# A change to a kernel

A Trainium2 kernel in raw Bass. Each change is traced through the code before it is run; then its result is given, and at the end why.

## The inputs

From the reference program:

~~~python
D_MODEL = 1024
BATCH = 1
SEQ = 256
DEPTH = 1
DEC_BATCH = 8
DEC_SEQ = 8
PAST_LEN = 2048
PAGE_SIZE = 128
MIX_WIDTH = D_MODEL
POOL_WIDTH = MIX_WIDTH // 2
GMLP_WIDTH = MIX_WIDTH - POOL_WIDTH
POOL_WINDOWS = (2, 4, 8, 16)
N_POOL_GROUPS = len(POOL_WINDOWS)
POOL_GROUP = POOL_WIDTH // N_POOL_GROUPS
POOL_HIST = max(POOL_WINDOWS) - 1
CHUNK = 128
N_GMLP_HEADS = 4
GMLP_HEAD = GMLP_WIDTH // N_GMLP_HEADS
IN_WIDTH = POOL_WIDTH + 2 * GMLP_WIDTH
N_EXPERT_GROUPS = 4
EXPERTS_PER_GROUP = 8
N_EXPERTS = N_EXPERT_GROUPS * EXPERTS_PER_GROUP
TOP_K_INNER = 2
D_EXPERT = D_MODEL // 2
PLE_DIM = 256
EPS = 1e-6
kernel_name = 'hybrid_pool_gmlp_hmoe_decode_step'
_drawn_inputs = setup_inputs
def setup_inputs(seed: int = 0) -> dict:
    key = jax.random.key(seed)
    ks = jax.random.split(key, 32)
    f = jnp.float32
    nrm = lambda k, shape, s: jax.random.normal(k, shape, f) * s
    gain = lambda k, shape: 1.0 + 0.05 * jax.random.normal(k, shape, f)
    return {
        'x_prompt': nrm(ks[0], (BATCH, SEQ, D_MODEL), 1.0),
        'x_sample': nrm(ks[1], (DEC_BATCH, DEC_SEQ, D_MODEL), 1.0),
        'state_pool': nrm(ks[2], (DEPTH, DEC_BATCH, POOL_HIST, POOL_WIDTH), 0.5),
        'p_prompt': nrm(ks[3], (DEPTH, BATCH, SEQ, PLE_DIM), 1.0),
        'p_sample': nrm(ks[4], (DEPTH, DEC_BATCH, DEC_SEQ, PLE_DIM), 1.0),
        'g_mix': gain(ks[5], (DEPTH, D_MODEL)),
        'w_in': nrm(ks[6], (DEPTH, D_MODEL, IN_WIDTH), D_MODEL ** -0.5),
        'w_pool': nrm(ks[7], (DEPTH, N_POOL_GROUPS, POOL_GROUP, POOL_GROUP), POOL_GROUP ** -0.5),
        'pool_scale': gain(ks[8], (DEPTH, POOL_WIDTH)),
        'g_v': gain(ks[9], (DEPTH, GMLP_WIDTH)),
        'b_v': nrm(ks[10], (DEPTH, GMLP_WIDTH), 0.02),
        'w_spatial': nrm(ks[11], (DEPTH, N_GMLP_HEADS, CHUNK, CHUNK), CHUNK ** -0.5),
        'b_spatial': gain(ks[12], (DEPTH, N_GMLP_HEADS, CHUNK)),
        'w_out': nrm(ks[13], (DEPTH, MIX_WIDTH, D_MODEL), MIX_WIDTH ** -0.5),
        'g_ffn': gain(ks[14], (DEPTH, D_MODEL)),
        'w_rg': nrm(ks[15], (DEPTH, D_MODEL, N_EXPERT_GROUPS), D_MODEL ** -0.5),
        'b_rg': nrm(ks[16], (DEPTH, N_EXPERT_GROUPS), 0.01),
        'w_re': nrm(ks[17], (DEPTH, D_MODEL, N_EXPERTS), D_MODEL ** -0.5),
        'b_re': nrm(ks[18], (DEPTH, N_EXPERTS), 0.01),
        'w_eg': nrm(ks[19], (DEPTH, N_EXPERTS, D_MODEL, D_EXPERT), D_MODEL ** -0.5),
        'w_eu': nrm(ks[20], (DEPTH, N_EXPERTS, D_MODEL, D_EXPERT), D_MODEL ** -0.5),
        'w_ed': nrm(ks[21], (DEPTH, N_EXPERTS, D_EXPERT, D_MODEL), D_EXPERT ** -0.5),
        'w_ple': nrm(ks[22], (DEPTH, PLE_DIM, D_MODEL), PLE_DIM ** -0.5),
        'g_ple': gain(ks[23], (DEPTH, D_MODEL)),
        'w_ple_gate': nrm(ks[24], (DEPTH, D_MODEL, D_MODEL), D_MODEL ** -0.5),
        'g_final': gain(ks[25], (D_MODEL,)),
    }
def setup_inputs(seed=0):
    import zlib
    import numpy as np
    out = dict(_drawn_inputs(seed))
    spreads = {}
    factors = {'b_v': 2.726, 'b_rg': 4.766, 'b_re': 5.126, 'g_ple': 7.73}
    for name, (base, spread) in spreads.items():
        noise = np.random.default_rng([zlib.crc32(name.encode()), seed]).standard_normal(out[name].shape)
        drawn = base * np.exp(spread * noise) if base else spread * noise
        out[name] = __import__('jax').numpy.asarray(drawn.astype(out[name].dtype))
    for name, factor in factors.items():
        out[name] = (out[name] * factor).astype(out[name].dtype)
    return out
~~~

## The kernel

This version passes the check below. Parts that the changes do not touch are left out, as marked.

~~~python
from contextlib import ExitStack
import numpy as np
import concourse.bass as bass
from concourse import mybir
from concourse.alu_op_type import AluOpType as ALU
ACT = mybir.ActivationFunctionType
AX = mybir.AxisListType
F32 = mybir.dt.float32
F32R = mybir.dt.float32r
BF16 = mybir.dt.bfloat16
I32 = mybir.dt.int32
U32 = mybir.dt.uint32
P = 128
D = 1024
KC = D // P
SEQ, DEC_B, DEC_L = 256, 8, 8
NS = DEC_B * DEC_L
NT = SEQ + NS
TILES = 3
ROWS = [P, P, NS]
W = 512
NG = 4
# ... lines 23 to 25 left out
EXT = EXT_S + DEC_B * EXT_B
# ... lines 27 to 31 left out
PASSES = -(-NT // SLOTS)
HALF = 64
PAIRS = NE // 2
RING = 6
BLOCK = 512
MBLOCKS = 8
UBLOCKS = 4
SBLOCKS = 3
SPLIT = SBLOCKS * BLOCK
UNITS = 12
# ... lines 42 to 45 left out
def need(eng, sem, value):
    if not (isinstance(value, int) and value <= 0):
        eng.wait_ge(sem, value)
def chain(eng, sem):
    count = [0]
    def link(ins):
        count[0] += 1
        ins.then_inc(sem, 1)
        eng.wait_ge(sem, count[0])
    return link
def build(nc, x_prompt, x_sample, state_pool, p_prompt, p_sample, g_mix, w_in, w_pool, pool_scale,
# ... lines 57 to 60 left out
    with ctx:
        ctx.enter_context(nc.allow_non_contiguous_dma(reason="small transposed weights"))
        def sem(name):
            return ctx.enter_context(nc.semaphore(name))
        hn_rows = nc.dram_tensor("hn_rows", (NT, D), F32, kind="Internal").ap()
        moe_rows = nc.dram_tensor("moe_rows", (2 * NT, D), F32, kind="Internal").ap()
# ... lines 67 to 71 left out
        w_in_v = w_in[0].rearrange("(p k) n -> p k n", k=KC)
        w_out_v = w_out[0].rearrange("(k p) n -> p k n", p=P)
        w_gate_v = w_ple_gate[0].rearrange("(p k) n -> p (k n)", k=KC)
        def sb(name, shape, dt=F32, stack=ctx):
            return stack.enter_context(nc.sbuf_tensor(name, shape, dt))
        ring = sb("ring", [P, RING, MBLOCKS * BLOCK])
        h = sb("h", [P, TILES, D])
        ple = sb("ple", [P, TILES, D])
        w_ple_sb = sb("w_ple_sb", [P, 2, D])
        xg = sb("xg", [2 * SLOTS, D])
# ... lines 82 to 93 left out
        with ExitStack() as mixer:
            def sa(name, shape, dt=F32):
                return sb(name, shape, dt, mixer)
            perm = sa("perm", [P, TILES, KC, P])
            nT = sa("nT", [P, KC, TILES * P])
            mixT = sa("mixT", [P, KC, NT])
            vt = sa("vt", [P, TILES, W])
            g_row = sa("g_row", [P, D])
            wsT = sa("wsT", [P, NG, P])
            rt = sa("rt", [P, KC, NG + NE])
            cols = sa("cols", [P, 4 + 4 * 16 + 16 + 6 * TILES + 2 * TILES])
            rows = sa("rows", [1, P + NG * P + NG * NS])
# ... lines 106 to 110 left out
        with ExitStack() as experts:
            hi = sb("hi", [P, HI_RING, SPLIT], F32R, experts)
            lo = sb("lo", [P, LO_RING, SPLIT], F32R, experts)
            xr = sb("xr", [P, KC, 2, 2, HALF], F32R, experts)
# ... lines 115 to 119 left out
            yc = sb("yc", [SLOTS, D], F32, experts)
            yo = sb("yo", [SLOTS, D], F32, experts)
        p_tok = mixT[:, 0:3, 0:PLE]
        pT = ple[:, 2, D - 2 * TILES * P:D].rearrange("p (k t) -> p k t", k=2)
        small_w = ring[:, 5, 0:2 * D]
        gv_row, bv_row = ring[:, 5, 2 * D:2 * D + W], ring[:, 5, 2 * D + W:3 * D]
        wsp = small_w[:, 0:W].rearrange("p (h s) -> p h s", h=NG)
        hist = small_w[0:DEC_B * HIST, W:2 * W]
        wpl = small_w[:, 2 * W:3 * W].rearrange("p (g d) -> p g d", g=NG)
        bd_raw, bd = (small_w[0:NS, a:a + NG * NS].rearrange("p (h t) -> p h t", h=NG)
                      for a in (3 * W, 3 * W + NG * NS))
# ... lines 131 to 137 left out
        bss = rows[0:1, P + NG * P:P + NG * (P + NS)]
        lgT = mixT[:, :, :].rearrange("p a b -> p (a b)")[0:NG + NE, 0:TILES * P]
        hp_out = perm[0:HIST, 0].rearrange("p a b -> p (a b)")[:, 0:W]
        a_new = perm[:, 0, NG:KC, 0:NS]
        hs_out = perm[0:NS, 1].rearrange("p a b -> p (a b)")[:, 0:W]
        junk = win[:, :, :, :].rearrange("p a g n -> p (a g n)")[:, 0:TILES * D].rearrange(
            "p (t d) -> p t d", t=TILES)
        zp = ext[:, :, HIST:EXT_S]
        zs = ext[:, :, EXT_S:EXT].rearrange("p g (b n) -> p g b n", b=DEC_B)
# ... lines 147 to 171 left out
        s_g, m_1, m_t, e_2 = (take_t(1) for _ in range(4))
        pen = take_t(NG)
        taken[0] += taken[0] % 2
        before, ones_b = low_ones[:, 0, :], low_ones[:, 1, :]
        tok_f = cols[:, 68:68 + 2 * TILES].rearrange("p (t c) -> p t c", t=TILES)
        ps = ctx.enter_context(nc.psum_tensor("ps", [P, 8, 512], F32))
# ... lines 178 to 183 stand in the diff
        gvb_in, bd_in = sem("gvb_in"), sem("bd_in")
        ple_in, last_in = sem("w_ple_in"), sem("last_half_in")
        raw_in = [sem(f"raw_in{s}") for s in range(RING)]
        ident_s, const_s, pool_c = sem("ident_ready"), sem("consts_ready"), sem("pool_chain")
        ws_masked, bd_ready = sem("ws_masked"), sem("bd_ready")
        vec_c, pass_c = sem("vector_chain"), sem("pass_chain")
        sq, ms, rt_s = sem("squares_summed"), sem("mean_squares"), sem("roots")
        normed, nT_s, nT_f = sem("rows_normed"), sem("normed_transposed"), sem("transposes_copied")
        pT_s, pT_f, ple_s, ple_f = sem("p_transposed"), sem("pT_copied"), sem("ple_done"), sem("ple_copied")
        ht_s, set_s, hist_f, wsp_f = sem("hist_in_transposed"), sem("setup_transposed"), sem("hist_copied"), sem("wsT_copied")
        a_s, a_f, v_s, v_f, u_s, u_f = (sem(n) for n in (
            "a_done", "a_copied", "v_done", "v_gelu", "u_done", "u_gelu"))
        v_ms, v_rt, v_n, v_out = sem("v_variance"), sem("v_root"), sem("v_normed"), sem("v_stored")
        hst_s, hst_f, hst_out = sem("hist_transposed"), sem("hist_rows_copied"), sem("hist_stored")
        pooled, pl_s, pl_f = sem("pooled"), sem("pool_mixed"), sem("pool_scaled")
        sp_s, sp_f, wo_s, h_s = sem("spatial_done"), sem("gated"), sem("w_out_done"), sem("h_ready")
# ... lines 200 to 207 left out
        turns = sem("pool_turns")
        pass_done, scattered, experts_done = sem("pass_done"), sem("all_scattered"), sem("experts_done")
        hi_ready, lo_ready, unit_done = sem("hi_ready"), sem("lo_ready"), sem("unit_done")
        gu_copied, t_done, silu_done, h_step, hr_ready = (sem(n) for n in (
            "gate_up_copied", "gate_up_transposed", "silu_done", "hidden_step", "hidden_ready"))
        y_copied, y_added, y_scat = sem("y_copied"), sem("y_added"), sem("y_scattered")
# ... lines 214 to 220 stand in the diff
        tr2, cp2, gt_s, sig_s, h3_s, y_s, out_s = (sem(n) for n in (
            "transposed2", "copied2", "gate_done", "sigmoid_done", "h_final", "y_ready", "y_stored"))
        block = ctx.enter_context(nc.Block())
        def over_pass(eng, one_pass):
            one_pass(0)
            eng.wait_ge(most_r, 1)
            busiest = eng.value_load(most[0:1, 0:1], min_val=0, max_val=NT)
            with eng.If(busiest > SLOTS):
                with eng.Fori(1, PASSES) as q:
                    with eng.If(busiest > q * SLOTS):
                        one_pass(q)
            return busiest
        def over_rounds(eng, q, step):
            step(q * ROUNDS, 0, q, True, False)
            with eng.Fori(1, PAIRS) as i:
                step(q * ROUNDS + i, i, q, False, False)
            step(q * ROUNDS + PAIRS, PAIRS, q, False, True)
        def has(u, first, last):
            down_b = u // 2 == 2
            return down_b if last else not (first and down_b)
        def counted(u, first, last):
# ... lines 242 to 248 stand in the diff
        def _(sp):
            for t, r in enumerate(ROWS):
                sp.dma_start(h[0:r, t, :], x_rows[t]).then_inc(x_in[t], 16)
                if t == 0:
                    sp.dma_start(g_row[:, :], g_mix.partition_broadcast(P).rearrange(
                        "q o d -> q (o d)")).then_inc(g_row_in, 16)
            for slot, part in enumerate((0, 2, 1)):
                sp.dma_start(ring[:, slot, :].rearrange("p (k n) -> p k n", k=KC),
                             w_in_v[:, :, part * W:(part + 1) * W]).then_inc(raw_in[slot], 16)
                if slot == 0:
# ... lines 259 to 261 left out
                    sp.dma_start(wsp, w_spatial[0].rearrange("h t s -> t h s")).then_inc(setup_in, 16)
            for s in range(2):
                sp.dma_start(ring[:, 3 + s, :].rearrange("p (k n) -> p k n", k=4),
# ... lines 265 to 269 left out
            expert_w = [w_eg[0].rearrange("e (p k) n -> e p (k n)", k=KC),
                        w_eu[0].rearrange("e (p k) n -> e p (k n)", k=KC),
                        w_ed[0].rearrange("e (p j) n -> e p (j n)", j=4)]
            def load_round(n, i, q, first, last):
                for slot in range(RING):
                    if has(2 * slot, first, last):
                        sp.wait_ge(wo_s, 3)
                        sp.wait_ge(unit_done, (n - 1) * UNITS + 2 * slot + 2)
                        kind, of_b = ((0, 0), (1, 0), (2, -1), (0, 1), (1, 1), (2, 0))[slot]
                        src = expert_w[kind][bass.ds(i * 2 + of_b, 1), :, :].rearrange("o p n -> (o p) n")
                        if last:
                            cut = UBLOCKS * BLOCK
                            sp.dma_start(ring[:, slot, 0:cut], src[:, 0:cut]).then_inc(raw_in[slot], 16)
                            sp.dma_start(ring[:, slot, cut:], src[:, cut:]).then_inc(last_in, 16)
                        else:
                            sp.dma_start(ring[:, slot, :], src).then_inc(raw_in[slot], 16)
            def store_mixer():
                sp.wait_ge(hst_f, 2)
# ... lines 288 to 293 left out
                sp.dma_start(new_vchunk[0].rearrange("b l w -> (b l) w"), vt[0:NS, 2, :]).then_inc(v_out, 16)
            def store_hn():
                for t, r in enumerate(ROWS):
                    sp.wait_ge(normed, 3 + t + 1)
                    sp.dma_start(hn_rows[t * P:t * P + r, :],
# ... lines 299 to 305 stand in the diff
                    if slot == 1:
                        store_mixer()
                store_hn()
            def one_pass(q):
                def step(n, i, q, first, last):
                    (first_round if isinstance(n, int) and n == 0 else load_round)(n, i, q, first, last)
# ... lines 312 to 316 left out
            for s in range(2):
                sp.wait_ge(unit_done, UNITS * (PAIRS - 1) + 2 * (3 + s) + 2)
                sp.dma_start(ring[:, 3 + s, :], w_gate_v[:, 4 * D * s:4 * D * (s + 1)]).then_inc(gate_in, 16)
            sp.wait_ge(unit_done, UNITS * PAIRS)
            for c, g in enumerate((g_ple, g_final.rearrange("(o d) -> o d", o=1))):
                sp.dma_start(ring[:, 5, c * D:(c + 1) * D], g.partition_broadcast(P).rearrange(
                    "q o d -> q (o d)")).then_inc(gl_in, 16)
            sp.wait_ge(y_scat, 16 * NE)
# ... lines 325 to 331 stand in the diff
            sp.wait_ge(out_s, 16 * TILES)
            sp.wait_ge(hst_out, 32)
            sp.wait_ge(hist_kept, 16)
            sp.wait_ge(v_out, 16)
        @block.gpsimd
        def _(pool):
# ... lines 338 to 341 left out
            link(nc.gpsimd.memset(bd_raw, 0.0))
            for b in range(DEC_B):
                pool.dma_start(bd_raw[DEC_L * b:DEC_L * (b + 1), :, DEC_L * b:DEC_L * (b + 1)],
                               w_spatial[0].rearrange("h t s -> t h s")[0:DEC_L, :, 0:DEC_L]).then_inc(bd_in, 16)
# ... lines 346 to 358 left out
            pool.wait_ge(wsp_f, 2)
            nc.gpsimd.affine_select(out=bd, in_=bd, compare_op=ALU.is_ge, fill=0.0, base=0,
                                    pattern=[[0, NG], [1, NS]], channel_multiplier=-1).then_inc(bd_ready, 1)
            pool.wait_ge(row_in_s, 16)
            nc.gpsimd.tensor_copy(
                bss.rearrange("p (h b l) -> p h b l", h=NG, b=DEC_B),
                bsp[:, :, 0:DEC_L].unsqueeze(2).to_broadcast([1, NG, DEC_B, DEC_L])).then_inc(bd_ready, 1)
# ... lines 366 to 368 left out
            pool.wait_ge(pooled, NG + 1)
# ... lines 370 to 376 left out
            nc.gpsimd.affine_select(out=before, in_=ones_b, compare_op=ALU.is_gt, fill=0.0, base=0,
# ... lines 378 to 381 left out
            def gather(x, i):
# ... lines 383 to 388 left out
                for e in range(2):
                    nc.gpsimd.indirect_dma_start(
                        xg[e * SLOTS:(e + 1) * SLOTS, :], None, hn_rows,
                        bass.IndirectOffsetOnAxis(cur[:, e:e + 1].bitcast(U32), 0),
                        bounds_check=NT - 1, oob_is_err=False).then_inc(x_gath, 16)
            def scatter(x, i):
# ... lines 395 to 400 left out
                nc.gpsimd.indirect_dma_start(
                    moe_rows, bass.IndirectOffsetOnAxis(cur[:, 2:3].bitcast(U32), 0), yo[:, :], None,
                    bounds_check=2 * NT - 1, oob_is_err=False).then_inc(y_scat, 16)
            def step(n, i, q, first, last):
                if first:
# ... lines 406 to 409 left out
                if not first:
# ... lines 411 to 437 left out
        def _(pe):
            mm = nc.tensor.matmul
            def tr(out, in_):
                k = in_.shape[0]
                return nc.tensor.transpose(out, in_, ident[0:k, 0:k])
            pe.wait_ge(ident_s, 1)
            def transposes(t, r, bank, m):
                for k in range(KC):
                    last = tr(ps[:, bank + k // 4, (k % 4) * P:(k % 4) * P + m], perm[0:m, t, k, :])
                return last
            for t, r in enumerate(ROWS):
# ... lines 449 to 451 left out
                transposes(t, r, 4 + 2 * (t % 2), r).then_inc(nT_s, 1)
            w_a, w_v, w_u = (ring[:, s, :].rearrange("p (k n) -> p k n", k=KC) for s in range(3))
            pe.wait_ge(nT_f, 3)
            pe.wait_ge(raw_in[0], 16)
            for g in range(NG):
                for k in range(KC):
                    last = mm(ps[:, 4 + g, 0:NT], w_a[:, k, g * P:(g + 1) * P], nT[:, k, 0:NT],
                              start=k == 0, stop=k == KC - 1)
                last.then_inc(a_s, 1)
            pe.wait_ge(p_in, 16 * TILES)
            for t, r in enumerate(ROWS):
                for k in range(2):
                    n = 2 * t + k
                    last = tr(ps[:, n // 4, (n % 4) * P:(n % 4) * P + r],
                              p_tok[0:r, t, :].rearrange("p (q k) -> p k q", k=2)[:, k, :])
            last.then_inc(pT_s, 1)
            pe.wait_ge(setup_in, 32)
            for g in range(NG):
# ... lines 470 to 476 stand in the diff
            pe.wait_ge(hist_f, 1)
            for t, r in enumerate(ROWS):
                for k in range(KC):
                    last = mm(ps[0:r, t, :], nT[:, k, t * P:t * P + r], w_v[:, k, :],
                              start=k == 0, stop=k == KC - 1)
                last.then_inc(v_s, 1)
            pe.wait_ge(raw_in[2], 16)
            pe.wait_ge(wsp_f, 1)
            for g in range(NG):
                if g:
                    pe.wait_ge(a_f, g)
                for k in range(KC):
# ... lines 489 to 506 stand in the diff
            pe.wait_ge(const_s, 3)
            pe.wait_ge(row_in_s, 16)
            pe.wait_ge(u_f, 1)
            for g in range(NG):
                for c in range(2):
                    out = ps[:, g // 2, (g % 2) * SEQ + c * P:(g % 2) * SEQ + (c + 1) * P]
                    mm(out, vt[:, c, g * P:(g + 1) * P], wsT[:, g, :], start=True, stop=False)
                    mm(out, ones, bsp[:, g, :], start=False, stop=True)
                out = ps[:, 3, g * NS:(g + 1) * NS]
# ... lines 516 to 542 stand in the diff
                    last = mm(ps[0:NG + NE, LOGITS, t * P:t * P + r], rt[:, k, :], nT[:, k, t * P:t * P + r],
                              start=k == 0, stop=k == KC - 1)
                last.then_inc(lgT_s, 1)
            w_out_product(0, P)
            w_out_product(1, P)
            turn_hn(0, P)
            w_out_product(2, NS)
# ... lines 550 to 553 left out
            turn_hn(2, NS)
            logits(2, NS)
            pe.wait_ge(lgT_f, 1)
            for t in range(TILES):
                last = tr(ps[:, LOGIT_ROWS, t * (NG + NE):(t + 1) * (NG + NE)], lgT[:, t * P:(t + 1) * P])
            last.then_inc(lg_s, 1)
            def ple_product(n):
                t, half = n // 2, n % 2
# ... lines 562 to 565 left out
                for k in range(2):
                    done = mm(ps[0:ROWS[t], ple_bank[n], :], pT[:, k, t * P:t * P + ROWS[t]],
                              w_ple_sb[:, k, half * BLOCK:(half + 1) * BLOCK], start=k == 0, stop=k == 1)
# ... lines 569 to 572 left out
            for t in range(TILES):
                for c in range(t + 1):
                    mm(ps[:, PLACES, t * NE:(t + 1) * NE], before if c == t else ones_b, memb[:, c, :],
                       start=c == 0, stop=c == t)
            for c in range(TILES):
                last = mm(ps[:, PLACES, TILES * NE:(TILES + 1) * NE], ones_b, memb[:, c, :],
                          start=c == 0, stop=c == TILES - 1)
            last.then_inc(pos_s, 1)
            def pick_slots(q, n):
                bank, experts_n = ((FIRST_IDX, 2), (IDX, NE))[n]
                pe.wait_ge(sel_r, 2 * q + n + 1)
                for e in range(experts_n):
                    for t in range(TILES):
                        last = mm(ps[0:SLOTS, bank, 3 * e:3 * e + 3], sel[:, t, :, e], tok[:, t, :],
                                  start=t == 0, stop=t == TILES - 1)
                last.then_inc(idx_s, 1)
            def turn_x(x):
                pe.wait_ge(x_gath, (x + 1) * 32)
                for k in range(KC):
                    last = tr(p_x[:, k // 4, (k % 4) * P:(k % 4) * P + 2 * SLOTS],
                              xg[:, k * P:(k + 1) * P])
                last.then_inc(x_done, 1)
            def multiply(n, u, first, last):
                pe.wait_ge(lo_ready, n * UNITS + u + 1)
                slot, e, down = u // 2, u // 6, u % 6 >= 4
                for b in range(UBLOCKS):
# ... lines 599 to 607 left out
                    cut = slice(b * BLOCK, (b + 1) * BLOCK)
                    if b < SBLOCKS:
                        mm(out, parts, hi[:, u % HI_RING, cut], start=begin, stop=False)
                        done = mm(out, parts, lo[:, u % LO_RING, cut], start=False, stop=end)
                    else:
                        done = mm(out, z, ring[:, slot, blk * BLOCK:(blk + 1) * BLOCK],
                                  start=begin, stop=end)
                done.then_inc(unit_done, counted(u, first, last))
            def turn_hidden(x):
# ... lines 617 to 620 left out
                for c in range(2):
                    for j in range(4):
                        done = mm(p_t[:, c, j, :], gu[:, c, j, :], fold[:, :], start=True, stop=True)
                done.then_inc(t_done, 1)
            def step(n, i, q, first, last):
# ... lines 626 to 628 left out
                for u in range(UNITS):
                    if not has(u, first, last):
                        continue
                    if u == 4:
                        pe.wait_ge(hr_ready, x)
                        pe.wait_ge(y_added, x - 1)
                    if u == 10:
                        turn_x(n + 1)
                        pe.wait_ge(hr_ready, x + 1)
                        need(pe, y_added, x)
# ... lines 639 to 645 stand in the diff
            def one_pass(q):
                pick_slots(q, 0)
                if isinstance(q, int):
                    for n in (1, 2, 3):
                        ple_product(n)
                pe.wait_ge(most_r, 1)
# ... lines 652 to 664 left out
            for t, r in enumerate(ROWS):
                pe.wait_ge(cp2, t + 1)
                for half in range(2):
                    for k in range(KC):
                        w = ring[:, 3 + k // 4, (k % 4) * D + half * BLOCK:(k % 4) * D + (half + 1) * BLOCK]
                        last = mm(ps[0:r, 2 * t + half, :], nT[:, k, t * P:t * P + r], w,
                                  start=k == 0, stop=k == KC - 1)
                    last.then_inc(gt_s, 1)
                    if half == 0 and t < TILES - 1:
                        turn_rows(t + 1, ROWS[t + 1])
        @block.scalar
        def _(act):
            acti = nc.scalar.activation
            def norm(t, r, col, s_sq, s_ms, s_rt, base):
                acti(junk[0:r, t, :], h[0:r, t, :], ACT.Square,
                     accum_out=stat[0:r, col, t:t + 1]).then_inc(s_sq, 1)
                act.wait_ge(s_ms, base + t + 1)
                acti(stat[0:r, col + 2, t:t + 1], stat[0:r, col + 1, t:t + 1], ACT.Sqrt).then_inc(s_rt, 1)
# ... lines 683 to 686 left out
            act.dma_start(wpl, w_pool[0].rearrange("g c d -> c g d")).then_inc(wpl_in, 16)
            act.dma_start(bsp, b_spatial).then_inc(row_in_s, 16)
            act.dma_start(b_col[0:NG, :], b_rg.rearrange("o n -> n o")).then_inc(b_in, 16)
            act.dma_start(b_col[NG:NG + NE, :], b_re.rearrange("o n -> n o")).then_inc(b_in, 16)
            act.dma_start(gv_row, g_v.partition_broadcast(P).rearrange("q o d -> q (o d)")).then_inc(gvb_in, 16)
            act.dma_start(bv_row, b_v.partition_broadcast(P).rearrange("q o d -> q (o d)")).then_inc(gvb_in, 16)
            act.dma_start(rt[:, :, 0:NG], w_rg[0].rearrange("(p k) n -> p k n", k=KC)).then_inc(small_in, 16)
            act.dma_start(rt[:, :, NG:NG + NE], w_re[0].rearrange("(p k) n -> p k n", k=KC)).then_inc(small_in, 16)
# ... lines 695 to 700 stand in the diff
            act.wait_ge(v_ms, 3)
            acti(stat[:, 6, :], stat[:, 5, :], ACT.Sqrt).then_inc(v_rt, 1)
            for g in range(NG):
                act.wait_ge(u_s, g + 1)
# ... lines 705 to 712 stand in the diff
                acti(mixT[:, g, :], ps[:, 4 + g, 0:NT], ACT.Copy, scale=psc[:, g:g + 1]).then_inc(pl_f, 1)
            for t, r in enumerate(ROWS):
                act.wait_ge(h_s, t + 1)
                norm(t, r, 8, sq, ms, rt_s, 3)
            act.wait_ge(ex_in, 1)
            acti(grp_w[:, :, :], grp_x[:, :, :], ACT.Exp).then_inc(ge_s, 1)
            act.wait_ge(ex2_in, 1)
            acti(e_2[:, :, :], m_t[:, :, :], ACT.Exp).then_inc(e2_s, 1)
            def copy_ple(n):
                t, half = n // 2, n % 2
                act.wait_ge(ple_s, n + 1)
                acti(ple[0:ROWS[t], t, half * BLOCK:(half + 1) * BLOCK], ps[0:ROWS[t], ple_bank[n], :],
                     ACT.Copy).then_inc(ple_f, 1)
            def high_x(n):
                act.wait_ge(x_done, n + 1)
                for e in range(2):
                    last = acti(xr[:, :, e, 0, 0:SLOTS],
                                p_x.rearrange("p b (k s) -> p (b k) s", s=P)[:, :, e * SLOTS:(e + 1) * SLOTS],
                                ACT.Copy)
                last.then_inc(xhi_done, 1)
            def copy_y(x, units):
                act.wait_ge(unit_done, units)
                need(act, y_added, x)
                acti(yc[:, :].rearrange("p (b n) -> p b n", b=2), p_y[HALF:HALF + SLOTS, :, :],
                     ACT.Copy).then_inc(y_copied, 1)
            def high_w(n, i, q, u, first, last):
# ... lines 739 to 743 left out
                off = (u % 2) * UBLOCKS * BLOCK
                acti(hi[:, u % HI_RING, :], ring[:, u // 2, off:off + SPLIT],
                     ACT.Copy).then_inc(hi_ready, counted(u, first, last))
            def copy_gu(n, x, u):
                c = (u % 6) // 2
                act.wait_ge(unit_done, n * UNITS + u + 1)
                if c == 0:
                    need(act, t_done, x)
                acti(gu[:, c, :, :].rearrange("p j q -> p q j"),
                     p_gu[:, c, :].rearrange("p (q j) -> p q j", j=4), ACT.Copy).then_inc(gu_copied, 1)
            def silu(x):
                act.wait_ge(t_done, x + 1)
                need(act, hr_ready, x)
                acti(sg[:, :, :], p_t[:, 0], ACT.Silu).then_inc(silu_done, 1)
            def step(n, i, q, first, last):
                x = (q * PAIRS + i) * 2
                def high(*units):
                    for u in units:
# ... lines 762 to 767 stand in the diff
                    high(0)
                    copy_ple(0)
                    high(1)
                    for m in (1, 2, 3):
                        copy_ple(m)
# ... lines 773 to 776 left out
                    high(2)
                elif not last:
                    high_x(n)
                    high(0, 1, 2)
                if not first:
                    copy_y(x - 2, (n - 1) * UNITS + 12)
                if not last:
# ... lines 784 to 789 stand in the diff
                    high(6, 7)
                    copy_gu(n, x, 3)
                    high(8, 9)
                if not first:
                    copy_y(x - 1, n * UNITS + 6)
                if not last:
                    high(10)
                    silu(x)
                    high(11)
# ... lines 799 to 805 left out
            for t, r in enumerate(ROWS):
                act.wait_ge(scale2, t + 1)
                sig = (mixT[0:r, :, :].rearrange("p a b -> p (a b)") if t != 1 else win_flat[0:r, :])[:, 0:D]
                for half in range(2):
                    act.wait_ge(gt_s, 2 * t + half + 1)
                    acti(sig[:, half * BLOCK:(half + 1) * BLOCK], ps[0:r, 2 * t + half, :], ACT.Sigmoid,
                         scale=stat[0:r, 3, t:t + 1]).then_inc(sig_s, 1)
                acti(stat[0:1, 13, t:t + 1], stat[0:1, 14, t:t + 1], ACT.Sqrt)
                act.wait_ge(h3_s, 2 * t + 2)
                acti(ext_flat[0:r, 0:D], h[0:r, t, :], ACT.Square,
                     accum_out=stat[0:r, 8, t:t + 1]).then_inc(sq2, 1)
                act.wait_ge(ms2, 3 + t + 1)
                acti(stat[0:r, 10, t:t + 1], stat[0:r, 9, t:t + 1], ACT.Sqrt).then_inc(rt2, 1)
        @block.vector
        def _(dve):
            V = nc.vector
            link = chain(dve, vec_c)
            def mean_square(t, r, col, s_sq, s_ms, base):
                dve.wait_ge(s_sq, base + t + 1)
                V.tensor_scalar(stat[0:r, col + 1, t:t + 1], stat[0:r, col, t:t + 1], 1.0 / D, EPS,
                                ALU.mult, ALU.add).then_inc(s_ms, 1)
            def norm_rows(t, r, col, s_sq, s_ms, s_rt, base, gain, out, done):
# ... lines 828 to 831 left out
                if out is None:
                    out = perm[0:r, t].rearrange("p k q -> p q k")
                    src = src.rearrange("p (q k) -> p q k", k=KC)
                    g = g.rearrange("p (q k) -> p q k", k=KC)
                V.scalar_tensor_tensor(out=out, in0=src, scalar=stat[0:r, col + 3, t:t + 1], in1=g,
                                       op0=ALU.mult, op1=ALU.mult).then_inc(done, 1)
            def copy_turned(t, m, bank):
                V.tensor_copy(nT[:, :, t * P:t * P + m],
                              ps[:, bank:bank + 2, :].rearrange("p b (k s) -> p (b k) s", s=P)[:, :, 0:m]
                              ).then_inc(nT_f, 1)
# ... lines 842 to 846 left out
            for t, r in enumerate(ROWS):
                dve.wait_ge(nT_s, t + 1)
                copy_turned(t, r, 4 + 2 * (t % 2))
# ... lines 850 to 854 left out
            for g in range(NG):
                dve.wait_ge(a_s, g + 1)
                V.tensor_copy(zp[:, g, :], ps[:, 4 + g, 0:SEQ])
                V.tensor_copy(a_new[:, g, :], ps[:, 4 + g, SEQ:NT])
                V.tensor_copy(zs[:, g, :, HIST:EXT_B],
                              ps[:, 4 + g, SEQ:NT].rearrange("p (b l) -> p b l", b=DEC_B)).then_inc(a_f, 1)
# ... lines 861 to 867 left out
            for g in range(NG):
                last = V.tensor_copy(zs[:, g, :, 0:HIST],
                                     ps[:, 2, g * P:g * P + DEC_B * HIST].rearrange("p (b r) -> p b r", b=DEC_B))
# ... lines 871 to 873 left out
            for w in range(NG):
                d, dst = 1 << w, win[:, w % 2]
                a = 2 * d - 1
                link(V.tensor_tensor(dst[:, w:NG, a:EXT], src[:, w:NG, a:EXT], src[:, w:NG, a - d:EXT - d],
                                     ALU.add))
                src = dst
            for g in range(NG):
                s = win[:, g % 2, g, :]
                V.scalar_tensor_tensor(out=mixT[:, g, 0:SEQ], in0=s[:, HIST:EXT_S], scalar=1.0 / (2 << g),
                                       in1=zp[:, g, :], op0=ALU.mult, op1=ALU.subtract)
                link(V.scalar_tensor_tensor(
                    out=mixT[:, g, SEQ:NT].rearrange("p (b l) -> p b l", b=DEC_B),
                    in0=s[:, EXT_S:EXT].rearrange("p (b n) -> p b n", b=DEC_B)[:, :, HIST:EXT_B],
                    scalar=1.0 / (2 << g), in1=zs[:, g, :, HIST:EXT_B], op0=ALU.mult, op1=ALU.subtract))
                link(V.tensor_tensor(mixT[:, g, 0:16], s[:, HIST:HIST + 16], inv_n[:, g, :], ALU.mult))
                V.tensor_tensor(mixT[:, g, 0:16], mixT[:, g, 0:16], zp[:, g, 0:16],
                                ALU.subtract).then_inc(pooled, 1)
            for t, r in enumerate(ROWS):
# ... lines 892 to 894 left out
                V.tensor_scalar(stat[0:r, 5, t:t + 1], mv[0:r, t, 1:2], EPS, None, ALU.add).then_inc(v_ms, 1)
# ... lines 896 to 898 left out
            for t, r in enumerate(ROWS):
# ... lines 900 to 902 left out
                V.tensor_tensor(vt[0:r, t, :], vt[0:r, t, :], bv_row[0:r], ALU.add).then_inc(v_n, 1)
            dve.wait_ge(hst_s, 1)
            V.tensor_copy(hp_out, ps[0:HIST, 7, :]).then_inc(hst_f, 1)
            V.tensor_copy(hs_out, ps[0:NS, 2, :]).then_inc(hst_f, 1)
            V.tensor_scalar(stat[:, 15, :], stat[:, 15, :], 1.0, None, ALU.mult).then_inc(pooled, 1)
            dve.wait_ge(sp_s, 1)
            dve.wait_ge(u_f, NG)
            V.tensor_tensor(mixT[:, NG:KC, 0:SEQ], mixT[:, NG:KC, 0:SEQ],
                            ps[:, 0:2, :].rearrange("p b (g s) -> p (b g) s", g=2), ALU.mult).then_inc(sp_f, 1)
            V.tensor_tensor(mixT[:, NG:KC, SEQ:NT], mixT[:, NG:KC, SEQ:NT],
                            ps[:, 3, 0:NG * NS].rearrange("p (g s) -> p g s", g=NG), ALU.mult).then_inc(sp_f, 1)
            dve.wait_ge(hst_out, 32)
            dve.wait_ge(g_row_in, 32)
            for t, r in enumerate(ROWS):
# ... lines 917 to 930 stand in the diff
                            ALU.add).then_inc(lgT_f, 1)
            def bc(a, n):
                return a.to_broadcast([P, TILES, n])
            def groups(a):
                return a.rearrange("p t (g e) -> p t g e", g=NG)
# ... lines 936 to 951 left out
            link(V.tensor_scalar(pen, pen, -1.0, BIG, ALU.add, ALU.mult))
            for t in range(TILES):
                last = V.tensor_tensor(groups(em)[:, t], groups(le)[:, t],
                                       pen[:, t, :].unsqueeze(2).to_broadcast([P, NG, NE // NG]), ALU.add)
# ... lines 956 to 966 left out
            link(V.tensor_tensor(memb, oh1, oh2, ALU.add))
            V.memset(memb[NS:P, 2, :], 0.0).then_inc(memb_s, 1)
            dve.wait_ge(memb_s, 1)
            link(V.tensor_scalar(tmp, memb, -NOWHERE, NOWHERE, ALU.mult, ALU.add))
            link(V.tensor_copy(tok[:, :, 2:3], top_n[:, :, 1:2]))
            dve.wait_ge(pos_s, 1)
            link(V.tensor_tensor(place[:, :, :], tmp,
                                 ps[:, PLACES, 0:TILES * NE].rearrange("p (t e) -> p t e", t=TILES), ALU.add))
# ... lines 975 to 980 left out
            def first_slots(q, step):
# ... lines 982 to 986 left out
                step(V.tensor_scalar(r_a[:, 0:2], out[:, :, 0], float(EMPTY), None, ALU.add))
                V.tensor_tensor(row_in[:, 0:2], r_a[:, 0:2], out[:, :, 1], ALU.add).then_inc(rows_r, 1)
            def all_slots(q, step):
# ... lines 990 to 992 left out
                step(V.tensor_scalar(r_a, out[:, :, 0], float(EMPTY), None, ALU.add))
                step(V.tensor_tensor(r_a, r_a, out[:, :, 1], ALU.add))
                step(V.tensor_tensor(r_b, out[:, :, 2], e_row[0:SLOTS, :], ALU.is_equal))
                V.tensor_copy(row_in[:, 0:NE], r_a)
                V.scalar_tensor_tensor(out=row_out[:, 0:NE], in0=r_b, scalar=float(NT), in1=r_a,
                                       op0=ALU.mult, op1=ALU.add).then_inc(rows_r, 1)
# ... lines 999 to 1003 left out
            link(V.tensor_reduce(s_g, grp_w, AX.X, ALU.add))
            dve.wait_ge(e2_s, 1)
            link(V.tensor_scalar(m_1, e_2, 1.0, None, ALU.add))
# ... lines 1007 to 1009 left out
            def low_x(x):
                dve.wait_ge(xhi_done, x + 1)
                src = p_x.rearrange("p b (k s) -> p (b k) s", s=P)
                for e in range(2):
# ... lines 1014 to 1016 left out
                    last = V.tensor_copy(xz[:, :, e, 0:SLOTS], src[:, UBLOCKS - 1:KC:UBLOCKS, cut])
                last.then_inc(xr_ready, 1)
            def add_y(x):
                dve.wait_ge(y_copied, x + 1)
                need(dve, y_scat, x * 16)
                V.tensor_tensor(yo[:, :].rearrange("p (b n) -> p b n", b=2), p_y[0:SLOTS, :, :],
                                yc[:, :].rearrange("p (b n) -> p b n", b=2), ALU.add).then_inc(y_added, 1)
            steps = [link]
            def low_w(n, u, first, last):
                dve.wait_ge(hi_ready, n * UNITS + u + 1)
                wait_for_buffer(dve, n, u, last, LO_RING)
                off = (u % 2) * UBLOCKS * BLOCK
                V.tensor_tensor(lo[:, u % LO_RING, :], ring[:, u // 2, off:off + SPLIT],
                                hi[:, u % HI_RING, :].bitcast(F32),
                                ALU.subtract).then_inc(lo_ready, counted(u, first, last))
            def hidden(x, units):
                dve.wait_ge(silu_done, x + 1)
                need(dve, unit_done, units)
# ... lines 1035 to 1040 left out
            def step(n, i, q, first, last):
                x = (q * PAIRS + i) * 2
                def low(*units):
                    for u in units:
                        low_w(n, u, first, last)
                if isinstance(n, int) and n == 0:
                    dve.wait_ge(v_out, 16)
                    dve.wait_ge(wo_s, 3)
                    low(0, 1)
                    low_x(0)
                    choose(NE)
                    low(2)
                elif not last:
                    low_x(q * PAIRS + i)
                    low(0, 1)
# ... lines 1056 to 1061 stand in the diff
                    low(3)
                if first:
# ... lines 1064 to 1070 stand in the diff
                    add_y(x - 1)
                if not last:
                    low(10)
                    hidden(x, n * UNITS + 6)
                    low(11)
            def one_pass(q):
                if not isinstance(q, int):
# ... lines 1078 to 1082 left out
                        dve.wait_ge(pass_c, (q - 1) * each + count[0])
                    step_q(V.tensor_scalar(place[:, :, :], place[:, :, :], float(-SLOTS), None, ALU.add))
                    first_slots(q, step_q)
                    steps[0] = step_q
                over_rounds(dve, q, step)
            over_pass(dve, one_pass)
# ... lines 1089 to 1096 stand in the diff
                    dve.wait_ge(h2_s, 2 * t + c + 1)
                V.tensor_tensor(perm[0:r, t].rearrange("p k q -> p q k"),
                                h[0:r, t, :].rearrange("p (q k) -> p q k", k=KC),
                                ring[0:r, 5, 0:D].rearrange("p (q k) -> p q k", k=KC), ALU.mult).then_inc(nrm2, 1)
                mean_square(t, r, 0, sq2, ms2, 0)
                dve.wait_ge(rt2, t + 1)
# ... lines 1103 to 1106 left out
            for t, r in enumerate(ROWS):
                sig = (mixT[0:r, :, :].rearrange("p a b -> p (a b)") if t != 1 else win_flat[0:r, :])[:, 0:D]
                for half in range(2):
                    cut = slice(half * BLOCK, (half + 1) * BLOCK)
                    dve.wait_ge(sig_s, 2 * t + half + 1)
                    link(V.tensor_tensor(ple[0:r, t, cut], ple[0:r, t, cut], sig[:, cut], ALU.mult))
                    V.tensor_tensor(h[0:r, t, cut], h[0:r, t, cut], ple[0:r, t, cut], ALU.add).then_inc(h3_s, 1)
                norm_rows(t, r, 8, sq2, ms2, rt2, 3, ring[:, 5, D:2 * D], ple[0:r, t, :], y_s)
# ... lines 1115 to 1117 left out
_OUTS = [(1, SEQ, D), (DEC_B, DEC_L, D), (1, 1, HIST, W), (1, DEC_B, HIST, W), (1, DEC_B, DEC_L, W)]
# ... lines 1119 to 1133 left out
~~~

## The check

Each version is built for the chip and then run in the instruction-level simulator with its race detector on. The run must end, and the outputs must be finite and agree with the reference within bounds. A version can fail by a data race, a semaphore race, a deadlock, NaN or inf, wrong values, a read of memory that it has not written, or a refusal by the build. The simulator fills memory that was never written with NaN and refuses most reads of bytes that still belong to an earlier tile.

## Change 1, to the kernel above

~~~diff
--- before.py
+++ after.py
@@ -178,6 +178,7 @@
         p_gu, p_t, p_y, p_x = ps[:, 0:2, :], ps[:, 2, :], ps[:, 3:5, :], ps[:, 5:7, :]
         IDX, FIRST_IDX, LOGITS, LOGIT_ROWS, PLACES = 7, 4, 6, 7, 5
         p_t = p_t[:, 0:2 * 4 * SLOTS].rearrange("p (g j s) -> p g j s", g=2, j=4)
+        h_bank, hn_bank = (4, 2, 0), (6, 4, 2)
         x_in = [sem(f"x_in{t}") for t in range(TILES)]
         g_row_in, p_in, small_in, row_in_s = sem("g_row_in"), sem("p_in"), sem("small_in"), sem("bias_in")
         setup_in, wpl_in = sem("setup_in"), sem("w_pool_in")
@@ -214,7 +215,7 @@
         cur_in, cur_out, x_gath = sem("gather_rows_set"), sem("scatter_rows_set"), sem("x_gathered")
         x_done, xhi_done, xr_ready = sem("x_transposed"), sem("x_high"), sem("x_ready")
         scale2 = sem("gate_scale")
-        moe_in = [sem(f"moe_in{t}") for t in range(TILES)]
+        moe_in = [[sem(f"moe_in{t}_{c}") for c in range(2)] for t in range(TILES)]
         gate_in, gl_in = sem("gate_in"), sem("last_gains_in")
         h2_s, sq2, ms2, rt2, nrm2 = (sem(n) for n in (
             "moe_added", "squares2", "mean_squares2", "roots2", "rows_gained"))
@@ -242,7 +243,8 @@
             return {(True, False, 3): 3, (False, True, 4): 5, (False, True, 5): 7}.get((first, last, u), 1)
         def wait_for_buffer(eng, n, u, last, size):
             if last:
-                eng.wait_ge(unit_done, n * UNITS + u - 3 - size)
+                before = u + (UNITS - 1 - u) // size * size
+                eng.wait_ge(unit_done, (n - 1) * UNITS + before + 1)
             elif not (isinstance(n, int) and n * UNITS + u < size):
                 eng.wait_ge(unit_done, n * UNITS + u - size + 1)
         @block.sync
@@ -299,7 +301,7 @@
                                  perm[0:r, t].rearrange("p k q -> p (k q)")).then_inc(hn_out, 16)
             def first_round(n, i, q, first, last):
                 for slot, tenant, count, kind, e in ((0, a_s, NG, 0, 0), (1, v_s, TILES, 1, 0),
-                                                     (5, pl_s, NG, 2, 0), (3, wo_s, TILES, 0, 1),
+                                                     (5, sp_s, 1, 2, 0), (3, wo_s, TILES, 0, 1),
                                                      (4, wo_s, TILES, 1, 1)):
                     sp.wait_ge(tenant, count)
                     sp.dma_start(ring[:, slot, :], expert_w[kind][e]).then_inc(raw_in[slot], 16)
@@ -325,7 +327,7 @@
             for t, r in enumerate(ROWS):
                 for c in range(2):
                     sp.dma_start(ring[0:r, c, t * D:(t + 1) * D],
-                                 moe_rows[c * NT + t * P:c * NT + t * P + r, :]).then_inc(moe_in[t], 16)
+                                 moe_rows[c * NT + t * P:c * NT + t * P + r, :]).then_inc(moe_in[t][c], 16)
             for t, r in enumerate(ROWS):
                 sp.wait_ge(y_s, t + 1)
                 sp.dma_start(y_rows[t], ple[0:r, t, :]).then_inc(out_s, 16)
@@ -470,7 +472,11 @@
                 last = tr(ps[:, 2, g * P:g * P + DEC_B * HIST], hist[:, g * P:(g + 1) * P])
             last.then_inc(ht_s, 1)
             for g in range(NG):
-                last = tr(ps[:, 3, g * P:(g + 1) * P], wsp[:, g, :])
+                tr(ps[:, 3, g * P:(g + 1) * P], wsp[:, g, :])
+            pe.wait_ge(bd_in, 16 * DEC_B)
+            pe.wait_ge(a_f, NG)
+            for g in range(NG):
+                last = tr(ps[0:NS, 7, g * NS:(g + 1) * NS], bd_raw[:, g, :])
             last.then_inc(set_s, 1)
             pe.wait_ge(raw_in[1], 16)
             pe.wait_ge(pT_f, 1)
@@ -489,18 +495,19 @@
                     last = mm(ps[:, 3 + g, 0:NT], w_u[:, k, g * P:(g + 1) * P], nT[:, k, 0:NT],
                               start=k == 0, stop=k == KC - 1)
                 last.then_inc(u_s, 1)
-            pe.wait_ge(a_f, NG)
+            pe.wait_ge(wsp_f, 2)
             pe.wait_ge(v_f, 3)
-            pe.wait_ge(bd_in, 16 * DEC_B)
-            for g in range(NG):
-                last = tr(ps[0:NS, 0, g * NS:(g + 1) * NS], bd_raw[:, g, :])
-            last.then_inc(set_s, 1)
             for g in range(NG):
                 tr(ps[0:HIST, 7, g * P:(g + 1) * P], ext[:, g, EXT_S - HIST:EXT_S])
             for g in range(NG):
                 last = tr(ps[0:NS, 2, g * P:(g + 1) * P], a_new[:, g, :])
             last.then_inc(hst_s, 1)
-            pe.wait_ge(wsp_f, 2)
+            pe.wait_ge(wpl_in, 16)
+            pe.wait_ge(pooled, NG)
+            pe.wait_ge(u_f, NG)
+            pe.wait_ge(hst_f, 1)
+            for g in range(NG):
+                mm(ps[:, 4 + g, 0:NT], wpl[:, g, :], mixT[:, g, :], start=True, stop=True).then_inc(pl_s, 1)
             pe.wait_ge(v_n, 3)
             pe.wait_ge(ws_masked, 1)
             pe.wait_ge(bd_ready, 2)
@@ -516,27 +523,22 @@
                 mm(out, vt[0:NS, 2, g * P:(g + 1) * P], bd[:, g, :], start=True, stop=False)
                 last = mm(out, ones, bss[:, g * NS:(g + 1) * NS], start=False, stop=True)
             last.then_inc(sp_s, 1)
-            pe.wait_ge(wpl_in, 16)
-            pe.wait_ge(pooled, NG)
-            pe.wait_ge(u_f, NG)
-            pe.wait_ge(hst_f, 1)
-            for g in range(NG):
-                mm(ps[:, 4 + g, 0:NT], wpl[:, g, :], mixT[:, g, :], start=True, stop=True).then_inc(pl_s, 1)
             pe.wait_ge(raw_in[3], 16)
             pe.wait_ge(raw_in[4], 16)
             pe.wait_ge(pl_f, NG)
-            pe.wait_ge(sp_f, 2)
             pe.wait_ge(hst_f, 2)
             def w_out_product(t, r):
-                for half in range(2):
-                    for k in range(KC):
-                        w = ring[:, 3 + k // 4, (k % 4) * D + half * BLOCK:(k % 4) * D + (half + 1) * BLOCK]
-                        last = mm(ps[0:r, 2 * t + half, :], mixT[:, k, t * P:t * P + r], w,
-                                  start=k == 0, stop=k == KC - 1)
+                for n in range(2 * KC):
+                    half, k = ((n // 4) % 2, n % 4 + n // KC * 4) if t == 0 else (n // KC, n % KC)
+                    if t == 0 and n == KC:
+                        pe.wait_ge(sp_f, 2)
+                    w = ring[:, 3 + k // 4, (k % 4) * D + half * BLOCK:(k % 4) * D + (half + 1) * BLOCK]
+                    last = mm(ps[0:r, h_bank[t] + half, :], mixT[:, k, t * P:t * P + r], w,
+                              start=k == 0, stop=k == KC - 1)
                 last.then_inc(wo_s, 1)
             def turn_hn(t, r):
                 pe.wait_ge(normed, 3 + t + 1)
-                transposes(t, r, (6, 0, 2)[t], r).then_inc(nT_s, 1)
+                transposes(t, r, hn_bank[t], r).then_inc(nT_s, 1)
             def logits(t, r):
                 pe.wait_ge(nT_f, 3 + t + 1)
                 for k in range(KC):
@@ -639,7 +641,7 @@
                     if not last and u == 6:
                         turn_hidden(x)
                     multiply(n, u, first, last)
-                    if first and u == 1:
+                    if first and u == 3:
                         pick_slots(q, 1)
                 if not last:
                     turn_hidden(x + 1)
@@ -695,6 +697,7 @@
             act.dma_start(psc, pool_scale[0].rearrange("(g p) -> p g", p=P)).then_inc(small_in, 16)
             act.wait_ge(set_s, 1)
             acti(wsT[:, :, :], ps[:, 3, :].rearrange("p (h t) -> p h t", h=NG), ACT.Copy).then_inc(wsp_f, 1)
+            acti(bd, ps[0:NS, 7, 0:NG * NS].rearrange("p (h t) -> p h t", h=NG), ACT.Copy).then_inc(wsp_f, 1)
             for t, r in enumerate(ROWS):
                 act.wait_ge(v_s, t + 1)
                 acti(vt[0:r, t, :], ps[0:r, t, :], ACT.Gelu_apprx_tanh).then_inc(v_f, 1)
@@ -705,8 +708,6 @@
                 if g == 0:
                     act.wait_ge(pT_s, 1)
                 acti(mixT[:, NG + g, :], ps[:, 3 + g, 0:NT], ACT.Gelu_apprx_tanh).then_inc(u_f, 1)
-            act.wait_ge(set_s, 2)
-            acti(bd, ps[0:NS, 0, 0:NG * NS].rearrange("p (h t) -> p h t", h=NG), ACT.Copy).then_inc(wsp_f, 1)
             act.wait_ge(small_in, 48)
             for g in range(NG):
                 act.wait_ge(pl_s, g + 1)
@@ -762,6 +763,8 @@
                         high_w(n, i, q, u, first, last)
                 if not first:
                     copy_gu(n - 1, x - 1, 9)
+                if last:
+                    high(4, 5)
                 if isinstance(n, int) and n == 0:
                     act.wait_ge(hn_out, 16 * TILES)
                     act.wait_ge(lg_s, 1)
@@ -784,6 +787,7 @@
                     high(3)
                 if not first:
                     silu(x - 1)
+                if not (first or last):
                     high(4, 5)
                 if not last:
                     copy_gu(n, x, 1)
@@ -917,14 +921,14 @@
                 dve.wait_ge(wo_s, t + 1)
                 V.tensor_tensor(h[0:r, t, :].rearrange("p (b n) -> p b n", b=2),
                                 h[0:r, t, :].rearrange("p (b n) -> p b n", b=2),
-                                ps[0:r, 2 * t:2 * t + 2, :], ALU.add).then_inc(h_s, 1)
+                                ps[0:r, h_bank[t]:h_bank[t] + 2, :], ALU.add).then_inc(h_s, 1)
                 if t:
                     dve.wait_ge(nT_s, 3 + t)
-                    copy_turned(t - 1, P, (6, 0)[t - 1])
+                    copy_turned(t - 1, P, hn_bank[t - 1])
                 norm_rows(t, r, 8, sq, ms, rt_s, 3, g_row, None, normed)
             V.memset(lgT[:, NT:TILES * P], 0.0)
             dve.wait_ge(nT_s, 6)
-            copy_turned(2, NS, 2)
+            copy_turned(2, NS, hn_bank[2])
             dve.wait_ge(lgT_s, TILES)
             dve.wait_ge(b_in, 32)
             V.tensor_scalar(lgT[:, 0:NT], ps[0:NG + NE, LOGITS, 0:NT], b_col[:, :], None,
@@ -1056,6 +1060,8 @@
                     if first:
                         choose(NE)
                     low(2)
+                if last:
+                    low(4)
                 if not first:
                     add_y(x - 2)
                 if not last:
@@ -1064,7 +1070,7 @@
                     all_slots(q, steps[0])
                 if not first:
                     hidden(x - 1, n * UNITS)
-                    low(4, 5)
+                    low(*((5,) if last else (4, 5)))
                 if not last:
                     low(6, 7, 8, 9)
                 if not first:
@@ -1089,8 +1095,8 @@
             V.memset(spare[:, 1:2], 0.0).then_inc(experts_done, 1)
             dve.wait_ge(gl_in, 32)
             for t, r in enumerate(ROWS):
-                dve.wait_ge(moe_in[t], 32)
                 for c in range(2):
+                    dve.wait_ge(moe_in[t][c], 16)
                     V.scalar_tensor_tensor(out=h[0:r, t, :], in0=ring[0:r, c, t * D:(t + 1) * D],
                                            scalar=cw[0:r, c, t:t + 1], in1=h[0:r, t, :], op0=ALU.mult,
                                            op1=ALU.add).then_inc(h2_s, 1)
~~~

### Trace

1. The hunks, in order.
   - `h_bank = (4, 2, 0)` and `hn_bank = (6, 4, 2)`: new PSUM bank tables.
   - `moe_in` becomes a 3 by 2 list of semaphores.
   - `wait_for_buffer`, case `last`: new threshold on `unit_done`.
   - Ring slot 5's first expert load waits `sp_s` 1 instead of `pl_s` 4.
   - The two moe loads increment `moe_in[t][c]`.
   - `bd_raw` transposes move up, from bank 0 to bank 7, under one `set_s`.
   - Pool matmuls (banks 4 to 7) move ahead of the spatial ones; hist transposes wait `wsp_f` 2.
   - The `sp_f` wait moves inside `w_out_product`, whose tile 0 is reordered; products and turns use the new banks.
   - `pick_slots(q, 1)` moves from u 1 to u 3.
   - ScalarE copies `bd` right after `wsT`; in the last round it runs `high(4, 5)` early.
   - VectorE reads the new banks, runs `low(4)` early in the last round, and waits each `moe_in[t][c]` at 16.

2. `bd_raw` transposes. Bank 7 holds `a` for g 3. `pe.wait_ge(a_f, NG)` stands before them, and `a_f` sits on the last of three VectorE copies per g, so bank 7 has been read. `bd_in` 128 covers the eight DMAs that follow the linked memset. Could `a_f` depend on `set_s`? The printed VectorE loop waits only `a_s`; `ht_s` and `pT_s` are both raised earlier on TensorE. Lines 850 to 854 are left out. No cycle is printed.

3. Readers of that single `set_s`. ScalarE waits `set_s` 1, then reads bank 3 into `wsT` (`wsp_f` 1) and `ps[0:NS, 7, 0:256]` into `bd` (`wsp_f` 2). The increment is on the last bank 7 transpose, and the Trainium skill states that matmuls complete in program order, so bank 3 is covered too. GpSimd waits `wsp_f` 2 before masking `bd`. The next TensorE write to bank 7 is the hist transpose, after `pe.wait_ge(wsp_f, 2)`. This place closes.

4. Removing the later `a_f` wait: does the `a_new` read lose its guard? The wait now stands earlier on the same queue, so `a_new` and `ext` tails are written. Bank 2 for the sample transposes is covered by `v_f` 3.

5. Pool matmuls ahead of spatial. Banks 4, 5, 6 held u for g 1 to 3: `u_f` 4 closes them. Bank 7 held hist rows: `hst_f` 1 closes it. Could these waits cycle? VectorE reaches `hst_f` after pooling, `v_ms`, `v_rt`, `v_n` and `hst_s`; TensorE raised `hst_s` just before. ScalarE needs `v_ms` 3 and then `u_s`, which TensorE raised earlier. VectorE's `sp_s` wait comes after both `hst_f` increments. No cycle.
   Spatial then writes banks 0, 1 and 3. Banks 0 and 1 held v (`v_f` 3), bank 3 held u g 0 (`u_f`). VectorE may still read bank 2 for `hs_out`; nothing spatial touches bank 2. ScalarE's pool scaling reads banks 4 to 7 and overwrites `mixT[:, g, :]` only after that g's `pl_s`.

6. Slot 5 reuse under `sp_s`. The slot holds `wsp`, `hist`, `wpl`, `bd_raw`, `bd`, `gv_row`, `bv_row`. The `wpl` and transpose reads precede the sp_s matmul in TensorE order and complete first. `gv_row` and `bv_row` are read before `v_n` 3, which TensorE waits before spatial. GpSimd's mask is before `bd_ready` 2. `store_mixer` comes before this wait, so VectorE's later `hst_out` wait is not held up.

7. `w_out_product(0)`: n 0 to 3 give half 0, k 0 to 3; n 4 to 7 half 1, k 0 to 3; n 8 to 11 half 0, k 4 to 7; n 12 to 15 half 1, k 4 to 7. Each bank gets one start at k 0 and one stop at k 7. The two open groups sit in banks 4 and 5, so no start clears another group's bits, the PSUM hazard that the Trainium skill's PSUM page describes. Rows k below 4 are ready by `pl_f` 4, which also frees banks 4 to 7; rows k 4 up by `sp_f` 2 at n 8. Tile 1 writes banks 2 (`hst_f` 2) and 3 (`sp_f` 2, already passed). Tile 2 writes banks 0 and 1, also behind `sp_f`.

8. Turned rows. Tile 0 goes to banks 6, 7, free by `pl_f`. Tile 1 goes to 4, 5 after `normed` 5, which follows the VectorE add that read 4:6. Tile 2 goes to 2, 3 after `normed` 6, which follows the add on 2:4. VectorE reads `hn_bank[t - 1]` under `nT_s` 4, 5, and bank 2 under 6. Logits in bank 6 wait `nT_f` 4, so the tile 0 turn has been copied out. Adds read `ps[0:r, 0:2]` for tile 2, as written.

9. Later tenants. `ple_bank` is not printed. TensorE waits `lgT_f` 1 before `LOGIT_ROWS`; VectorE raises it after every h add and turned copy, so later products meet free banks 0 to 5. `PLACES` 5 and `FIRST_IDX` 4 follow the same line.

10. `pick_slots(q, 1)` at u 3. VectorE in the first round issues `low(3)` before `if first: all_slots`, so TensorE's unit 3 does not need `all_slots`. `choose(NE)` precedes `low(2)`, so `sel_r` 2 comes. ScalarE's `high(3)` precedes `silu` and `copy_gu(n, x, 1)`. `turn_x(n + 1)` stands at u 10, still after. Bank 7 is outside `p_gu`, `p_y`, `p_x`, `p_t`. No cycle here.

11. `wait_for_buffer` in the last round. Only u 4 and 5 run. The latest earlier tenant of index u modulo size is `before`: for size 4, u 4 gives 8 and a wait at 12(n-1)+9; for size 3, u 4 gives 10 and 12(n-1)+11; u 5 gives 11 and 12n. Each threshold is reached by previous-round units. `HI_RING` and `LO_RING` are left out; the formula finds the latest previous-round tenant for any size up to 12, and u 4 and u 5 differ for every size above 1. The local `before` does not touch the outer one.

12. Does the early `high(4, 5)` hang? It may need unit 11 of round n-1. That unit needs `hr_ready` and `y_added` from VectorE and ScalarE work of round n-1, already issued, not `copy_y(x - 2)` or `silu(x - 1)`, which follow. The slot 2 load waits 12(n-1)+6. `hi_ready` goes 12n, +5, +7; VectorE's `low(4)` wants 12n+5 and is met. `add_y(x - 2)` then gets `y_copied`, `hidden(x - 1)` its `silu`, and `low(5)` wants 12n+6, met by 12n+12. TensorE's unit 4 waits `lo_ready` 12n+5 and gets it. In a middle round `high(4, 5)` still follows `silu`; in the first, `if not (first or last)` excludes both.

13. `moe_in[t][c]`: one DMA, one semaphore, 16 each. VectorE waits for its own c before reading `ring[0:r, c, ...]`, and the c 1 add keeps its `h2_s` wait. This is tighter per operand and sound.

14. The riskiest new access is the `bd` transpose into bank 7, closed before by `a_f` 4 and after by `wsp_f` 2; next is slot 5 under `sp_s`, closed by matmul completion order. No fault was found; the left-out ring sizes and lines 850 to 854 leave a small remainder. The forecast is that the version passes.

Verdict before the run: it passes the check (chance of passing: 88 in 100).

### Result

The version passed the check.

## Why change 1 passed

A near version failed with a data race:

~~~text
RaceCondition: Single-core race (core 0)
WRITE(ring) without proper synchronization with prior op READ(ring) which is PE instruction #147, but this WRITE is only synchronized with PE instructions through #142. The current op is SDMA packets on HWDGE queue of SP (qSPDynamicHW) engines 0,1,2,3,4,5,6,7,8,9,10,11,12,13,14,15 (#22 on engine 0).
Prior Instruction I-869 :  PE Matmult out=[dt.float32@ps_set+1536:[[4096, 128], [1, 64]]] in=[dt.float32@ring_set+22272:[[24576, 64], [1, 64]], dt.float32@vt_set+1024:[[1536, 64], [1, 128]]] start_tensor_calc=True stop_tensor_calc=False tile_size=(64, 128) tile_position=(0, 0) 
[cut]
~~~

From that version to this one:

~~~diff
--- before.py
+++ after.py
@@ -244,5 +244,6 @@
         def wait_for_buffer(eng, n, u, last, size):
             if last:
-                eng.wait_ge(unit_done, n * UNITS + u - 3 - size)
+                before = u + (UNITS - 1 - u) // size * size
+                eng.wait_ge(unit_done, (n - 1) * UNITS + before + 1)
             elif not (isinstance(n, int) and n * UNITS + u < size):
                 eng.wait_ge(unit_done, n * UNITS + u - size + 1)
@@ -301,5 +302,5 @@
             def first_round(n, i, q, first, last):
                 for slot, tenant, count, kind, e in ((0, a_s, NG, 0, 0), (1, v_s, TILES, 1, 0),
-                                                     (5, pl_s, NG, 2, 0), (3, wo_s, TILES, 0, 1),
+                                                     (5, sp_s, 1, 2, 0), (3, wo_s, TILES, 0, 1),
                                                      (4, wo_s, TILES, 1, 1)):
                     sp.wait_ge(tenant, count)
~~~

The place most easily broken is ring slot 5. The change moves the pool matmuls, which carry `pl_s`, ahead of the spatial ones, which still read `bd` from that slot. The first expert load into slot 5 must therefore wait for the spatial group. The row `(5, sp_s, 1, 2, 0)` does this: `sp_s` is raised only on the last spatial matmul, after all four `bd` reads.

The near version kept `(5, pl_s, NG, 2, 0)`. Its message names the read. `ring_set+22272` is 5 × 4096 + 1792, the start of `bd` (3 × 512 + 256 = 1792); `vt_set+1024` is tile 2; `ps_set+1536` is bank 3. That is the g 0 matmul on `bd`. Four more spatial matmuls precede it, so #142 is the last pool matmul and #147 the read: the `pl_s` wait reached only #142. In the kernel before the change the pool matmuls came after the spatial ones, so `pl_s` covered `bd` too.

The deciding rule comes from the message and the code: a DMA write needs a wait covering another engine's prior read. The Trainium skill's tensor-engine page adds that matmuls complete in program order, so `sp_s` covers the earlier reads. The `wait_for_buffer` hunk is unconnected with this message.

On a chip. No chip run of this version is shown, and a pass in the simulator leaves that open.

The trace in hindsight. The forecast was right. Step 6 decided it: it placed the `wpl`, transpose and row reads before `sp_s`, and the near run shows that `bd` is the read which `pl_s` would miss. It lists `bd` among the slot's contents but closes only GpSimd's mask of it by name, leaving its matmul reads implied by "matmul completion order" in step 14.



Steps 2, 9 and 11 rest partly on left-out lines: the VectorE lines before the `a_f` loop, `ple_bank`, and the ring sizes. Step 10 leans on `choose`, whose body is not printed. The pass settles for the simulator that, on the paths this run executed, none of these deadlocks or races. Whether the old `wait_for_buffer` formula would fail by itself is not run; it equals the new one for sizes 2 and 4 and is one lower for size 3.

To carry over. When matmul groups change places, check each buffer reload that waits on one group's semaphore: it must now wait on whichever group reads the buffer last, or on a later one, here `sp_s` rather than `pl_s` for slot 5.
